# A change to a kernel

A Trainium2 kernel in Tile. Each change is traced through the code before it is run; then its result is given, and at the end why.

## The inputs

From the reference program:

~~~python
D_MODEL = 1024
BATCH = 1
SEQ = 256
DEPTH = 2
CHUNK = 64
Q_BLOCK = 128
MEM_LEN = 256
A_HEADS = 8
A_HEAD_DIM = 64
A_LEFT_CHUNKS = 8
A_BAND = (A_LEFT_CHUNKS + 1) * CHUNK
A_REL_MIN = -(CHUNK - 1)
A_REL_MAX = 256
A_REL_SIZE = A_REL_MAX - A_REL_MIN + 1
B_HEADS = 8
B_Q_LORA = 384
B_KV_LORA = 256
B_NOPE = 64
B_ROPE = 32
B_V = 64
ROPE_BASE = 10000.0
C_HEADS = 8
C_HEAD_DIM = 64
N_BRANCHES = 3
BRANCH_WIDTH = 512
A_COLS = 3 * A_HEADS * A_HEAD_DIM
B_COLS = B_Q_LORA + B_KV_LORA + B_ROPE
C_COLS = 3 * C_HEADS * C_HEAD_DIM
GATE_COLS = N_BRANCHES * D_MODEL
IN_COLS = A_COLS + B_COLS + C_COLS + C_HEADS + GATE_COLS
XA_HEADS = 4
XA_HEAD_DIM = 128
FFN_HIDDEN = ((8 * D_MODEL // 3 + 255) // 256) * 256
LN_EPS = 1e-5
RMS_EPS = 1e-6
HEAD_DIM = 64
SB_HEADS = 4
DIL_HEADS = 4
HGRN_HEADS = 4
HGRN_DK = 128
HGRN_DV = 128
SB_WIDTH = SB_HEADS * HEAD_DIM
DIL_WIDTH = DIL_HEADS * HEAD_DIM
HGRN_WIDTH = HGRN_HEADS * HGRN_DV
HGRN_KDIM = HGRN_HEADS * HGRN_DK
D_FF = 2816
def setup_inputs(seed=0):
    out = dict(first_inputs(seed))
    for name, value in second_inputs(seed + 1).items():
        if name != "x":
            out[name + "_2"] = value
    return out
def setup_inputs(seed=0):
    import zlib
    import numpy as np
    out = dict(_drawn_inputs(seed))
    spreads = {}
    factors = {'b_gate': 8.0,
     'b_q_norm': 8.0,
     'b_kv_norm': 8.0,
     'q_norm_g_2': 22.615,
     'k_norm_g_2': 8.0,
     'hgrn_norm_g_2': 6.507,
     'hgrn_lb_logits_2': 7.207}
    for name, (base, spread) in spreads.items():
        noise = np.random.default_rng([zlib.crc32(name.encode()), seed]).standard_normal(out[name].shape)
        drawn = base * np.exp(spread * noise) if base else spread * noise
        out[name] = __import__('jax').numpy.asarray(drawn.astype(out[name].dtype))
    for name, factor in factors.items():
        out[name] = (out[name] * factor).astype(out[name].dtype)
    return out
~~~

## The kernel

This version passes the check below. Parts that the changes do not touch are left out, as marked.

~~~python
import math
from collections import deque
from contextlib import ExitStack
import numpy as np
import concourse.bass as bass
from concourse import mybir
F32 = mybir.dt.float32
F32R = mybir.dt.float32r
U8 = mybir.dt.uint8
AF = mybir.ActivationFunctionType
ALU = mybir.AluOpType
AX = mybir.AxisListType
L = 2
# ... lines 14 to 28 left out
ORDER = (3, 4, 1, 0, 5, 2, 6)
LAST = (0, 1)
RING = 7
BUFS = {"raw": 3, "bc": 3, "mr": 2, "X": 2, "S0": 12, "S1": 11, "T": 4, "s": 9}
NBITS = 7
def _chunks(w, n, kc):
    l, k, full = w.shape
    a = w.reshape(l, k // (128 * kc), kc, 128, full // n, n).transpose(0, 4, 1, 3, 2, 5)
    return np.ascontiguousarray(a).reshape(l, full // n, k // (128 * kc), 128, kc * n)
def _gate_up(g, u):
    l, k, f = g.shape
    both = np.concatenate([g.reshape(l, k, f // 256, 256), u.reshape(l, k, f // 256, 256)], axis=3)
    return _chunks(both.reshape(l, k, 2 * f), 512, 2)
def _constants():
# ... lines 43 to 46 left out
    c["ident"] = np.eye(128, dtype=f)
# ... lines 48 to 53 left out
    c["masks"] = m
# ... lines 55 to 63 left out
    inv = 10000.0 ** (-np.arange(32, dtype=f) * 2.0 / 64)
    ang = np.arange(256, dtype=f)[:, None] * inv.astype(f)[None, :]
    c["rope"] = np.stack([np.cos(ang), np.sin(ang)], axis=1).astype(f).reshape(2, 128, 2, 32)
    c["invf"] = (10000.0 ** (-np.arange(16, dtype=f) / 16)).astype(f).reshape(1, 16)
    return c
def _layout(inp):
    g = {n: np.asarray(a) for n, a in inp.items()}
# ... lines 71 to 90 left out
    o["x"] = g["x"].reshape(S, D)
    o["mem"] = g["mem"].reshape(S, D)
    o["pos"] = g["positions"].reshape(S, 1)
    o["c"] = g["c_2"]
    for n in ("ln_mix_g", "ln_mix_b", "ln_xa_g", "ln_xa_b", "ln_ffn_g", "ln_ffn_b", "b_gate", "b_forget", "b_q_norm",
              "b_kv_norm", "q_norm_g_2", "k_norm_g_2", "hgrn_norm_g_2", "hgrn_lb_logits_2"):
# ... lines 97 to 106 stand in the diff
        }
        for t in range(2):
            for n, b in (("X", BUFS["X"]), ("S", BUFS[f"S{t}"]), ("T", BUFS["T"]), ("s", BUFS["s"])):
                self.pools[f"{n}{t}"] = pool(f"{n}{t}", b)
            self.pools[f"m{t}"] = pool(f"m{t}", 1, space=bass.MemoryType.PSUM)
            self.pools[f"a{t}"] = pool(f"a{t}", 3, space=bass.MemoryType.PSUM)
        self.t = 0
        self.dram = ctx.enter_context(tc.tile_pool(name="dram", bufs=1, space=bass.MemoryType.DRAM))
        self.n = 0
        self.state = {}
        self.side = [deque(), deque()]
        self.spare, self.deep, self.lag, self.loads = False, 0, LAG, 0
    def probe(self, name, ap):
        if self.probes and name in self.probes:
            self.nc.sync.dma_start(self.probes[name], ap)
# ... lines 122 to 128 stand in the diff
        return t
    def ps(self, tag="a"):
        return self.tile(tag, [128, 512])
    def small(self, n):
        return self.tile("s", [128, 12])[:, :n]
# ... lines 134 to 147 stand in the diff
        return task
    def advance(self, task):
        try:
            next(task[0])
        except StopIteration as e:
            task[1], task[2] = e.value, True
            self.side[self.t].remove(task)
    def pump(self):
        for task in list(self.side[self.t]):
            self.advance(task)
    def done(self, task):
        while not task[2]:
# ... lines 160 to 172 left out
    def mm3(self, ps, x, kt, w, off, n, first, last):
        nc = self.nc
        xh, xl = x[0][kt // 4][:, kt % 4, :], x[1][kt // 4][:, kt % 4, :]
        wh, wl = w[0][:, off:off + n], w[1][:, off:off + n]
        nc.tensor.matmul(ps, xh, wh, start=first, stop=False)
        nc.tensor.matmul(ps, xl, wh, start=False, stop=False)
        nc.tensor.matmul(ps, xh, wl, start=False, stop=last)
    def wide(self, x, aps, n, kc):
        ps = self.ps("m")
        cs = aps.shape[0]
        for c in range(cs):
            w = yield ("w", aps[c], kc * n)
# ... lines 185 to 189 left out
    def narrow(self, x, kts, ap, acc, first, last):
        rows = ap.rearrange("(k p) n -> k p n", p=128)
        kts = list(kts)
        while kts:
            n = 2 if last and len(kts) == 2 else 1
            ws = []
            for kt in kts[:n]:
                ws.append((kt, (yield ("w", rows[kt], 1024))))
            for h in range(2):
                for kt, w in ws:
                    self.mm3(acc[h], x, kt, w, h * 512, 512, first and kt == ws[0][0], last and kt == kts[-1])
            kts, first = kts[n:], False
            self.pump()
    def split(self, ps, n, to=None, at=0):
# ... lines 204 to 209 left out
    def blocks_T(self, src, n):
        ps = self.ps()
        for j in range(n):
            self.nc.tensor.transpose(ps[:, j * 128:(j + 1) * 128], src[:, j * 128:(j + 1) * 128], self.ident)
        return ps
    def transposed(self, src, n):
        parts = [self.split(self.blocks_T(src[:, b * 128:], min(4, n - b)), min(4, n - b) * 128) for b in range(0, n, 4)]
        return [p[0] for p in parts], [p[1] for p in parts]
    def rstd(self, v, n, scale, eps):
        nc = self.nc
        a, r = self.small(n), self.small(n)
        nc.vector.tensor_scalar(a, v, scale, eps, op0=ALU.mult, op1=ALU.add)
        nc.gpsimd.tensor_tensor(r, a, self.mhalf[:, :n], op=ALU.pow)
        return r
    def layer_norm(self, x, acc, gb):
        nc = self.nc
        z = self.tile("X", [128, D])
        st, mv = self.small(12), self.small(2)
        for h in range(2):
            c = slice(h * 512, h * 512 + 512)
            nc.vector.scalar_tensor_tensor(z[:, c], x[:, c], ALPHA, acc[h], op0=ALU.mult, op1=ALU.add)
# ... lines 231 to 233 left out
        for h in range(2):
            c = slice(h * 512, h * 512 + 512)
            nc.vector.scalar_tensor_tensor(z[:, c], z[:, c], mv[:, 0:1], gb[0][:, c], op0=ALU.subtract, op1=ALU.mult)
            nc.vector.scalar_tensor_tensor(z[:, c], z[:, c], r, gb[1][:, c], op0=ALU.mult, op1=ALU.add)
        return z
    def modulated(self, x, sc, sh):
        nc = self.nc
        h, ms = self.tile("X", [128, D]), self.small(2)
        for i in range(2):
            c = slice(i * 512, i * 512 + 512)
            nc.scalar.activation(h[:, c], x[:, c], AF.Square, scale=D ** -0.5, accum_out=ms[:, i:i + 1])
        m, r = self.small(1), self.small(1)
        nc.gpsimd.tensor_scalar(m, ms[:, 0:1], RMS_EPS, None, op0=ALU.add)
        nc.gpsimd.tensor_tensor(m, m, ms[:, 1:2], op=ALU.add)
        nc.gpsimd.tensor_tensor(r, m, self.mhalf[:, :1], op=ALU.pow)
        parts = []
        for i in range(2):
# ... lines 251 to 254 left out
            for j in range(4):
                k, b = slice(i * 4 + j, i * 4 + j + 1), slice(j * 128, j * 128 + 128)
                if j < MS:
                    nc.scalar.activation(y[:, b], ps[:, b], AF.Identity, scale=sc[:, k], bias=sh[:, k])
                else:
                    nc.vector.tensor_scalar(y[:, b], ps[:, b], sc[:, k], sh[:, k], op0=ALU.mult, op1=ALU.add)
# ... lines 261 to 264 left out
            parts.append((hi, lo))
        return [p[0] for p in parts], [p[1] for p in parts]
    def gated_add(self, x, acc, g):
        nc = self.nc
        y = self.tile("X", [128, D])
        for i in range(2):
            c = slice(i * 512, i * 512 + 512)
            nc.vector.tensor_tensor(y[:, c], acc[i], g[:, c], op=ALU.mult)
            nc.vector.tensor_tensor(y[:, c], y[:, c], x[:, c], op=ALU.add)
        return y
    def ffn(self, x, gu, dn, exps=False):
        nc = self.nc
        acc, todo = None, None
        ng = FH // 256
        def down(h, j):
            yield from self.narrow(h, range(2), dn[j * 256:j * 256 + 256], acc, j == 0, j == ng - 1)
        for j in range(ng):
            if self.t == 0:
# ... lines 283 to 289 stand in the diff
            if todo is not None:
                yield from down(todo, j - 1)
            todo = self.transposed(a[:, 256:], 2)
# ... lines 293 to 300 stand in the diff
        for b in range(0, nh, n):
            ps = self.ps()
            g = list(range(b, b + n))
            for i, h in enumerate(g):
                for u in range(t + 1):
                    o = (i * (t + 1) + u) * 128
                    self.nc.tensor.matmul(ps[:, o:o + 128], qT(h), kT(u, h), start=True, stop=True)
            yield g, ps
    def values(self, t, g, p, v, o, dv):
        nc = self.nc
        ps = self.blocks_T(p, 4)
        pT = self.tile("T", [128, 512])
        nc.scalar.copy(pT, ps)
        steps = [(i, u) for i in range(len(g)) for u in range(t + 1)]
        for i, u in sorted(steps, key=lambda k: k[::-1]) if dv < 128 else steps:
            h = g[i]
            b, r, c = (i * (t + 1) + u) * 128, h * dv % 128, h * dv // 128 * 128
            nc.tensor.matmul(o[r:r + dv, c:c + 128], v(u, h), pT[:, b:b + 128], start=u == 0, stop=u == t)
    def exponentials(self, t, nh, qT, kT, scale, bias=None, mult=None):
        nc = self.nc
        nk = 128 * (t + 1)
        for g, ps in self.scores(t, nh, qT, kT):
# ... lines 323 to 327 left out
            if bias is not None:
                nc.vector.scalar_tensor_tensor(s3, p3, scale, bias(g), op0=ALU.mult, op1=ALU.add)
                nc.vector.tensor_reduce(mx, s3, axis=AX.X, op=ALU.max, negate=True)
                src, sc, mb = s, 1.0, mx
            else:
                nc.vector.tensor_reduce(mx, p3, axis=AX.X, op=ALU.max, negate=True)
                mb = self.small(n)
                nc.vector.tensor_scalar(mb, mx, scale, None, op0=ALU.mult)
                src, sc = ps, scale
            for i, h in enumerate(g):
                c = slice(i * nk, (i + 1) * nk)
                if mult is None:
                    nc.scalar.activation(s[:, c], src[:, c], AF.Exp, bias=mb[:, i:i + 1], scale=sc, accum_out=sums[:, i:i + 1])
                else:
                    nc.scalar.activation(s[:, c], src[:, c], AF.Exp, bias=mb[:, i:i + 1], scale=sc)
                    nc.vector.scalar_tensor_tensor(s[:, c], s[:, c], 1.0, mult, op0=ALU.mult, op1=ALU.mult, accum_out=sums[:, i:i + 1])
# ... lines 344 to 346 left out
    def softmax(self, t, nh, qT, kT, v, dv, scale, bias=None, mult=None):
        o, last = None, None
        for g, s in self.exponentials(t, nh, qT, kT, scale, bias, mult):
            yield
            if last:
                o = o or self.ps()
                self.values(t, *last, v, o, dv)
                yield
            last = g, s
        o = o or self.ps()
        self.values(t, *last, v, o, dv)
        yield
        return o
    def attention(self, t, nh, qT, kT, v, dv, scale, **k):
        o = yield from self.softmax(t, nh, qT, kT, v, dv, scale, **k)
# ... lines 362 to 366 left out
    def copied(self, ps, tag="T", n=512):
# ... lines 368 to 377 left out
        self.qz[t] = self.tile("E", [128, 1024]).rearrange("p (a b) -> p a b", a=8)
# ... lines 379 to 381 left out
    def wide_heads(self, src, nh, w):
        nc = self.nc
        out = []
        for b in range(0, nh, 4):
            ps = self.ps()
            for j in range(4):
                nc.tensor.transpose(ps[:w, j * 128:(j + 1) * 128], src[:, (b + j) * w:(b + j + 1) * w], self.ident)
            t = self.tile("S", [128, 4, 128])
            nc.scalar.copy(t.rearrange("p a b -> p (a b)")[:w, :], ps[:w, :])
            out.append(t)
        return out
    def rope(self, eng, x1, x2, cs, nh, half):
# ... lines 394 to 397 left out
        for o, i, m in ((0, x1, cos), (1, x2, sin), (2, x2, cos), (3, x1, sin)):
            eng.tensor_tensor(p[o], i, m, op=ALU.mult)
        eng.tensor_tensor(x1, p[0], p[1], op=ALU.subtract)
        eng.tensor_tensor(x2, p[2], p[3], op=ALU.add)
    def rms_cols(self, ps, n, g):
        nc = self.nc
        y, sq, ms = self.copied(ps, n=n), self.tile("T", [128, 512]), self.small(1)
        nc.scalar.activation(sq[:, :n], y[:, :n], AF.Square, accum_out=ms)
# ... lines 406 to 408 left out
    def softplus_parts(self, out, z):
        nc = self.nc
        nc.scalar.activation(out, z, AF.Abs)
        nc.scalar.activation(out, out, AF.Exp, scale=-1.0)
        nc.scalar.activation(out, out, AF.Ln, bias=1.0)
# ... lines 414 to 418 left out
        ps = self.ps()
# ... lines 420 to 426 left out
    def mixer(self, l, t, xT):
        nc, io, st = self.nc, self.io, self.state[l]
# ... lines 429 to 433 left out
        def gates(n):
            if t == 0:
                st["bg", n] = self.row(io["b_gate"][l, n])
            out = []
            for h in range(2):
                ps = yield from self.wide(xT, main[6 + 2 * n + h], 512, 2)
                g = self.tile("S", [128, 512])
# ... lines 441 to 448 stand in the diff
                ps = yield from self.wide(y, io["w_branch"][l * 3 + n, h], 512, 2)
                m = merged[:, h * 512:h * 512 + 512]
                if n == 0:
                    nc.vector.tensor_tensor(m, ps, gs[h], op=ALU.mult)
                else:
                    nc.vector.tensor_tensor(gs[h], ps, gs[h], op=ALU.mult)
                    nc.gpsimd.tensor_tensor(m, m, gs[h], op=ALU.add)
        q = self.copied((yield from self.wide(xT, main[0], 512, 2)))
        self.queries(t, self.blocks_T(q, 4), 4, 0)
        k = self.copied((yield from self.wide(xT, main[1], 512, 2)))
# ... lines 459 to 463 left out
        st["av", t] = self.copied((yield from self.wide(xT, main[2], 512, 2)), "S")
        rel = st["rel"]
        ya = self.beside(self.attention(
            t, 8, lambda h: self.qz[t][:, h, :], lambda u, h: st["ak", u][:, h // 2, :],
            lambda u, h: st["av", u][:, h * 64:h * 64 + 64], 64, 0.125,
            bias=lambda g: rel[g[0] // 4][:, g[0] % 4:g[0] % 4 + len(g), :128 * (t + 1)][:, :, ::-1]))
        ga = yield from gates(0)
        if t == 0:
            st["bf"] = self.row(io["b_forget"][l], 8, "c_bf")
            st["gq"] = self.tile("bc", [128, D])
# ... lines 474 to 476 left out
        ps = yield from self.wide(xT, io["w_b0"][l, 0], 424, 2)
        kr, z = self.tile("kr", [128, 32]), self.small(8)
        nc.vector.tensor_copy(kr, ps[:, 384:416])
        nc.vector.tensor_tensor(z, ps[:, 416:424], st["bf"], op=ALU.add)
        cq = self.rms_cols(ps, 384, st["gq"])
        cqT = self.transposed(cq, 3)
        ps = yield from self.wide(xT, io["w_b1"][l, 0], 256, 4)
        ckvT = self.transposed(self.rms_cols(ps, 256, st["gkv"]), 2)
        yield from branch(0, self.done(ya), ga)
        q = self.tile("E", [128, 1024])[:, :768]
        for g in range(3):
            ps = yield from self.wide(cqT, io["w_uq"][l, g], 256, 3)
# ... lines 489 to 491 left out
        k = self.tile("E", [128, 1024])[:, :768]
        k3 = k.rearrange("p (a b) -> p a b", a=8)
        v = self.tile("S", [128, 8, 64])
        for g in range(2):
            ps = yield from self.wide(ckvT, io["w_ukv"][l, g], 512, 2)
# ... lines 497 to 505 left out
        yb = self.beside(self.attention(
            t, 8, lambda h: bqT[h // 4][:96, h % 4, :], lambda u, h: st["bk", u][h // 4][:96, h % 4, :],
            lambda u, h: st["bv", u][:, h, :], 64, 96 ** -0.5, bias=lambda g: self.mask(self.masks[:, 0], t, len(g))))
        F = self.forget(st, t, z)
        qa, ka = (self.tile("E", [128, 1024])[:, :528].rearrange("p (a b) -> p a b", a=8) for _ in range(2))
# ... lines 511 to 514 left out
        ps = yield from self.wide(xT, main[3], 512, 2)
        nc.scalar.copy(qa[:, :, 0:64], ps.rearrange("p (a b) -> p a b", a=8))
        ps = yield from self.wide(xT, main[4], 512, 2)
        nc.scalar.copy(ka[:, :, 0:64], ps.rearrange("p (a b) -> p a b", a=8))
        st["cv", t] = self.copied((yield from self.wide(xT, main[5], 512, 2)), "S")
        cqT2 = self.wide_heads(qa.rearrange("p a b -> p (a b)"), 8, 66)
        st["ck", t] = self.wide_heads(ka.rearrange("p a b -> p (a b)"), 8, 66)
        yc = self.beside(self.attention(
            t, 8, lambda h: cqT2[h // 4][:66, h % 4, :], lambda u, h: st["ck", u][h // 4][:66, h % 4, :],
            lambda u, h: st["cv", u][:, h * 64:h * 64 + 64], 64, 0.125, bias=lambda g: self.mask(self.masks[:, 1], t, len(g))))
# ... lines 525 to 531 left out
        acc = [self.ps(), self.ps()]
        yield from self.narrow(mT, range(8), io["w_mo"][l], acc, True, True)
        return acc
    def rel_bias(self, l):
        nc, src = self.nc, self.io["rel"]
        out = []
        for i in range(2):
            b = self.tile("E", [128, 1024]).rearrange("p (a b) -> p a b", a=4)
            nc.sync.dma_start(b, bass.AP(tensor=src.tensor, offset=(l * 8 + i * 4) * 384, ap=[[1, 128], [384, 4], [1, 256]]))
# ... lines 541 to 544 left out
        nc, st = self.nc, self.state[l]
        st["memT"] = []
        for u in range(2):
            m = self.tile("E", [128, D])
            nc.sync.dma_start(m, self.io["mem"][u * 128:(u + 1) * 128, :])
            hi, lo = (self.tile("E", [128, D], F32R) for _ in range(2))
# ... lines 551 to 556 left out
        nc, io, st = self.nc, self.io, self.state[l]
        ps = [self.ps(), self.ps()]
# ... lines 559 to 571 left out
    def cross(self, l, t, x):
        nc, io, st = self.nc, self.io, self.state[l]
# ... lines 574 to 582 left out
        parts = list(self.exponentials(1, 4, lambda h: qT[:, h, :], lambda u, h: st["xk", u][:, h, :], 128 ** -0.5))
# ... lines 584 to 591 left out
        acc = [self.ps(), self.ps()]
# ... lines 593 to 595 left out
        st = self.state[l]
# ... lines 597 to 599 left out
    def first(self, t):
        nc, io = self.nc, self.io
# ... lines 602 to 604 left out
        for l in range(L):
            self.state.setdefault(l, {})
            xT = self.transposed(x, 8)
            acc = yield from self.mixer(l, t, xT)
            x = self.layer_norm(x, acc, self.norms(l, t, "mix"))
            self.probe(f"mix{l}{t}", x)
            acc = yield from self.cross(l, t, x)
            x = self.layer_norm(x, acc, self.norms(l, t, "xa"))
            self.probe(f"xa{l}{t}", x)
            acc = yield from self.ffn(self.transposed(x, 8), io["w_gu0"][l], io["w_dn0"][l], l < L - 1)
# ... lines 615 to 617 left out
    def mod_units(self):
        nc, io = self.nc, self.io
# ... lines 620 to 623 left out
        for l in range(L):
            mod = self.tile("c", [128, 72])
# ... lines 626 to 628 left out
                    raw, d = self.tile("mr", [128, 512]), slice(i * 512, i * 512 + 512)
# ... lines 630 to 646 left out
        st = self.state["second", l]
# ... lines 648 to 653 left out
    def lower_bounds(self):
        nc, io = self.nc, self.io
# ... lines 656 to 669 left out
        for l in range(L):
            lb, a, om, c, ca, off = (self.tile("c", [128, 4]) for _ in range(6))
# ... lines 672 to 690 left out
    def hgrn_parts(self, l, t, qs, ps_z):
        nc = self.nc
        a, c, ca, om, off = self.lb[l]
# ... lines 694 to 707 left out
        nc.scalar.activation(lp, lp, AF.Exp, scale=-1.0)
        nc.scalar.activation(lp, lp, AF.Ln, bias=1.0)
# ... lines 710 to 716 left out
    def hgrn(self, l, t, qs, ps_z):
        qT, kT, G = yield from self.hgrn_parts(l, t, qs, ps_z)
        yield
        nc, st = self.nc, self.state["second", l]
        v4 = lambda x: x.rearrange("p (a b) -> p a b", a=4)
        AT = self.tile("S", [128, 512])
        ps = self.ps()
# ... lines 724 to 726 left out
        nc.vector.tensor_tensor(v4(AT), v4(ps), self.ident.unsqueeze(1).to_broadcast([128, 4, 128]), op=ALU.mult)
# ... lines 728 to 752 left out
        nc.scalar.activation(e, G, AF.Exp)
        nc.vector.tensor_tensor(e, e, qT, op=ALU.mult)
        ps = self.ps()
# ... lines 756 to 759 left out
    def stick(self, t, kT, v):
        nc, o, last = self.nc, None, None
        nk = 128 * (t + 1)
        for g, ps in self.scores(t, 4, lambda h: self.qz[t][:, h, :], kT):
            n = len(g)
            z, a, T = self.tile("T", [128, 512]), self.tile("T", [128, 512]), self.tile("T", [128, 512])
            nc.vector.scalar_tensor_tensor(z.rearrange("p (a b) -> p a b", a=n), ps.rearrange("p (a b) -> p a b", a=n), 0.125,
                                           self.mask(self.mask2, t, n), op0=ALU.mult, op1=ALU.add)
            self.softplus_parts(a, z)
            nc.vector.scalar_tensor_tensor(a, z, 0.0, a, op0=ALU.max, op1=ALU.add)
            for i in range(n):
                c = slice(i * nk, (i + 1) * nk)
                nc.vector.tensor_tensor_scan(T[:, c][:, ::-1], self.ones[:, :nk], a[:, c][:, ::-1], 0.0, op0=ALU.mult, op1=ALU.add)
            nc.vector.tensor_tensor(z, z, T, op=ALU.subtract)
            nc.scalar.activation(z, z, AF.Exp)
            yield
            if last:
                o = o or self.ps()
                self.values(t, *last, v, o, 64)
                yield
            last = g, z
        o = o or self.ps()
        self.values(t, *last, v, o, 64)
        yield
        return o
    def normed_heads(self, t, ps, g):
# ... lines 786 to 790 left out
        nc.vector.tensor_reduce(r, sq, axis=AX.X, op=ALU.add)
# ... lines 792 to 796 left out
    def mixer2(self, l, t, xT):
        nc, io, st = self.nc, self.io, self.state["second", l]
        w = io["w_in2"][l]
        if t == 0:
            for n, src, k in (("qg", "q_norm_g_2", 64), ("kg", "k_norm_g_2", 64), ("hg", "hgrn_norm_g_2", 128)):
                st[n] = self.row(io[src][l], k, f"c_{n}")
        k2, v2 = (self.tile("S", [128, 512]) for _ in range(2))
# ... lines 804 to 810 left out
        def hgrn_all(qs, z):
            A = yield from self.hgrn(l, t, qs, z)
            while ("ih", t) not in st:
# ... lines 814 to 821 left out
            for h in range(4):
                s = slice(h * 128, h * 128 + 128)
                nc.scalar.activation(yh[:, s], o[:, s], AF.Square, accum_out=ms[:, h:h + 1])
            r = self.rstd(ms, 4, 1.0 / 128, RMS_EPS)
            while ("gs", t) not in st:
                yield
            for h in range(4):
                s = slice(h * 128, h * 128 + 128)
                nc.vector.scalar_tensor_tensor(yh[:, s], o[:, s], r[:, h:h + 1], st["gs", t][:, s], op0=ALU.mult, op1=ALU.mult)
            return self.transposed(yh, 4)
        def dilated():
            o = yield from self.softmax(
                t, 4, lambda h: self.qz[t][:, 4 + h, :], lambda u, h: st["k2", u][:, 256 + h // 2 * 128:256 + h // 2 * 128 + 128],
                lambda u, h: st["v2", u][:, 256 + h * 64:256 + h * 64 + 64], 64, 0.125,
                bias=lambda g: self.mask(self.dil[:, 0], t, len(g)), mult=self.dil[:, 1] if t else self.dil[:, 1, 128:])
            self.split(o, 256, y, 256)
        def sticks():
            o = yield from self.stick(t, lambda u, h: st["k2", u][:, h // 2 * 128:h // 2 * 128 + 128],
                                      lambda u, h: st["v2", u][:, h * 64:h * 64 + 64])
            self.split(o, 256, y, 0)
        def group(n):
# ... lines 843 to 851 stand in the diff
            elif n == 1:
                nc.scalar.copy(v2[:, :256], ps[:, :256])
                qd = self.normed_heads(t, ps[:, 256:], st["qg"])
                self.queries(t, self.blocks_T(qd, 2), 2, 4)
            elif n == 2:
                nc.scalar.copy(v2[:, 256:], ps[:, 256:])
# ... lines 858 to 860 left out
            elif n == 0:
                p = self.blocks_T(self.copied(ps), 4)
                self.queries(t, p, 2, 0)
                nc.scalar.copy(k2[:, :256], p[:, 256:])
                tasks["s"] = self.beside(sticks())
            elif n == 5:
# ... lines 867 to 875 stand in the diff
        for n in ORDER:
            yield from group(n)
        parts = {}
        acc = [self.ps(), self.ps()]
        for i in LAST:
# ... lines 881 to 886 left out
            yield from self.narrow((p[0] * 2, p[1] * 2), range(4 * i, 4 * i + 4), io["w_out2"][l], acc, i == LAST[0], i == LAST[1])
        return acc
    def masks2(self):
        nc, io = self.nc, self.io
        b = self.tile("E", [128, 1024])
        self.mask2, self.dil = b[:, 0:256], b[:, 256:768].rearrange("p (m k) -> p m k", m=2)
        self.rope_cs = b[:, 768:896].rearrange("p (t m k) -> p t m k", t=2, m=2)
        nc.sync.dma_start(self.mask2, io["masks"][2])
        nc.sync.dma_start(self.dil, io["dil"].rearrange("m p k -> p m k"))
        nc.sync.dma_start(self.rope_cs, io["rope"].rearrange("t p m k -> p t m k"))
    def second(self, t, x):
        io = self.io
        for l in range(L):
            self.state.setdefault(("second", l), {})
            for i in range(3):
                sh, sc, g = self.mods_of(l, t, i)
                h = self.modulated(x, sc, sh)
                if i == 1:
                    acc = yield from self.mixer2(l, t, h)
                else:
                    n = 1 + i // 2
                    acc = yield from self.ffn(h, io[f"w_gu{n}"][l], io[f"w_dn{n}"][l])
                x = self.gated_add(x, acc, g)
                self.probe(f"second{l}{i}{t}", x)
        return x
    def thread(self, t):
        x = yield from self.first(t)
# ... lines 914 to 916 left out
    def position_rope(self):
        nc, io = self.nc, self.io
# ... lines 919 to 928 left out
        for step in (4096.0, 1.0):
            period = 2 * math.pi * step
            nc.vector.tensor_scalar(k, a, 1.0 / period, big, op0=ALU.mult, op1=ALU.add)
            nc.vector.tensor_scalar(k, k, -big, None, op0=ALU.add)
            for part in _parts(step):
                nc.vector.scalar_tensor_tensor(a, k, -part, a, op0=ALU.mult, op1=ALU.add)
# ... lines 935 to 937 left out
        nc.vector.scalar_tensor_tensor(b, b, -2 * math.pi, a, op0=ALU.mult, op1=ALU.add)
        nc.vector.tensor_scalar(cs[:, :, 0, :], b, math.pi / 2, pi_, op0=ALU.add, op1=ALU.min)
        nc.vector.tensor_scalar(cs[:, :, 1, :], a, pi_, -pi_, op0=ALU.min, op1=ALU.max)
        nc.vector.tensor_scalar(cs[:, :, 0, :], cs[:, :, 0, :], -pi_, None, op0=ALU.max)
        nc.scalar.activation(cs, cs, AF.Sin)
        return cs
    def setup(self):
        nc, io = self.nc, self.io
# ... lines 946 to 952 left out
    def setup_later(self):
        io = self.io
        self.tri = self.const([128, 128], io["tri"])
        self.masks = self.const([128, 2, 256], io["masks"][0:2].rearrange("m p k -> p m k"))
        self.posrope = self.position_rope()
        self.lb = self.lower_bounds()
        lev = self.tile("mr", [128, 512])
        self.lev = self.tile("c", [128, NBITS, 128], U8)
        for i in range(0, NBITS, 4):
            n = min(4, NBITS - i)
            if i:
                lev = self.tile("mr", [128, 512])
            self.nc.sync.dma_start(lev[:, :n * 128].rearrange("p (m k) -> p m k", m=n), io["lev"][i:i + n].rearrange("m p k -> p m k"))
            self.nc.vector.tensor_copy(self.lev[:, i:i + n, :].rearrange("p m k -> p (m k)"), lev[:, :n * 128])
    def run(self, until=None):
        self.setup()
        ahead, behind = self.thread(0), self.thread(1)
        queue, count, passed, seen = deque(), 0, 0, 0
        def step(g, v):
            self.t = int(g is behind)
# ... lines 973 to 978 left out
        want = step(ahead, None)
        other = None
        def follow(n):
            nonlocal other, seen
            while other is not None:
                if other[0] == "sync" and seen < passed:
                    seen += 1
                    other = step(behind, None)
                elif other[0] == "w" and len(queue) > n:
                    ap, w = queue.popleft()
                    assert str(other[1]) == str(ap)
                    other = step(behind, w)
                else:
                    break
        while want is not None and (until is None or count < until):
            if want[0] == "sync":
                follow(0)
                passed += 1
                want = step(ahead, None)
                continue
            w = self.weight(want[1], want[2])
            if want[0] == "w":
                queue.append((want[1], w))
            if count == 1:
                other = step(behind, None)
            if count == 8:
                self.setup_later()
            want = step(ahead, w)
            follow(self.lag)
            count += 1
            if self.spare:
                next(self.units, None)
# ... lines 1011 to 1016 stand in the diff
    out = []
    for _ in range(9):
        e = math.floor(math.log2(float(rest))) - 6
        unit = Fraction(2) ** e
        p = (rest // unit) * unit
        out.append(float(p))
        rest -= p
    return out
def kernel(**inputs):
    import concourse.bacc as _bacc
    import concourse.tile as _tile
    from concourse.bass_utils import run_bass_kernel_spmd as _run
    arrays = _layout(inputs)
    nc = _bacc.Bacc("TRN2", target_bir_lowering=False, num_devices=1)
    io = {n: nc.dram_tensor(f"in_{n}", a.shape, mybir.dt.from_np(a.dtype), kind="ExternalInput").ap() for n, a in arrays.items()}
    out = nc.dram_tensor("out_0", (S, D), F32, kind="ExternalOutput").ap()
    with _tile.TileContext(nc) as tc, ExitStack() as ctx:
        Program(ctx, tc, io, out).run()
    r = _run(nc, [{f"in_{n}": a for n, a in arrays.items()}], core_ids=[0])
    return r.results[0]["out_0"].reshape(1, S, D)
~~~

## The check

Each version is built for the chip and then run in the instruction-level simulator with its race detector on. The run must end, and the outputs must be finite and agree with the reference within bounds. A version can fail by a data race, a semaphore race, a deadlock, NaN or inf, wrong values, a read of memory that it has not written, or a refusal by the build. The simulator fills memory that was never written with NaN and refuses most reads of bytes that still belong to an earlier tile. Tile gives a tile its slot at its first write; tiles of one tag take their slots in the order in which the code first writes them, while other ready work may be reordered; a deadlock over slots is found when the kernel is built. The race detector takes semaphore waits and drains, with what follows from them, as order. Queue order serves between TensorE's matmuls and transposes, except in the row-tile case below; on another engine it does not order a compute instruction's write after an earlier compute instruction's read, whatever the distance. It also counts as data races, when nothing orders them, two engines on one PSUM bank and 32-partition quadrant, reads included; two matmuls from different row tiles of one tiling mode into one bank and quadrant; and two Pool instructions in which different Q7 cores both read or both write the same 16 partitions, the cores being counted from each operand's start partition. A wait on an engine's compute instruction covers its earlier compute instructions. Most reads of SBUF or PSUM bytes last written under another tensor's name are refused, padding included.

## Change 1, to the kernel above

~~~diff
--- before.py
+++ after.py
@@ -97,10 +97,335 @@
         o[n] = g[n]
     o.update(_constants())
     return {n: np.ascontiguousarray(a) for n, a in o.items()}
+SETS = {AF.Exp: "natural_log_exp_and_others", AF.Ln: "natural_log_exp_and_others", AF.Silu: "silu_and_others",
+        AF.Sigmoid: "sigmoid_and_others", AF.Sin: "trig_and_small"}
+NEXT = {
+    "PE": {"PE": 150, "ACT": 202, "DVE": 202, "POOL": 300, "SP": 300},
+    "ACT": {"PE": 55, "ACT": 0, "DVE": 32, "POOL": 100, "SP": 100},
+    "DVE": {"PE": 55, "ACT": 35, "DVE": 0, "POOL": 100, "SP": 100},
+    "POOL": {"PE": 60, "ACT": 40, "DVE": 35, "POOL": 0, "SP": 100},
+    "SP": {"PE": 135, "ACT": 95, "DVE": 95, "POOL": 130, "SP": 100},
+}
+OVERLAP = {"PE": 0, "ACT": 95, "DVE": 83, "POOL": 0, "SP": 0}
+TABLE = 1300
+class Op:
+    __slots__ = ("i", "eng", "name", "call", "args", "kw", "dur", "slot", "deps", "succ", "tiles", "set", "late", "start",
+                 "wait", "ready", "nbytes")
+class Tile:
+    __slots__ = ("pool", "seq", "uses", "left", "slot", "end", "ops", "make", "place", "last")
+class Recorder:
+    def __init__(self, nc):
+        self.nc, self.ops, self.tiles, self.pools, self.areas, self.masks = nc, [], {}, {}, {}, {}
+        self.psum, self.sketch = set(), _Sketch()
+        for attr, name in (("tensor", "PE"), ("scalar", "ACT"), ("vector", "DVE"), ("gpsimd", "POOL"), ("sync", "SP")):
+            setattr(self, attr, Engine(self, getattr(nc, attr), name))
+    def tile(self, pool, tag, bufs, shape, dt, name):
+        ap = self.sketch.tile(shape, dt, name)
+        if pool.space == bass.MemoryType.PSUM:
+            self.psum.add(ap.tensor.name)
+        return self.own(ap, tag, bufs, (pool, shape, dt, name))
+    def own(self, ap, pool, bufs, make):
+        t = Tile()
+        t.make, t.place = make, None
+        q = self.pools.setdefault(pool, [bufs, []])
+        t.pool, t.seq, t.uses, t.left, t.slot, t.end, t.ops = pool, len(q[1]), 0, 0, None, 0, []
+        q[1].append(t)
+        self.tiles[ap.tensor.name] = t
+        return ap
+    def area(self, ap):
+        key = (ap.offset, tuple(map(tuple, ap.ap)), ap.tensor.name in self.psum)
+        if key not in self.masks:
+            (pitch, parts), *dims = key[1]
+            p0, off = divmod(ap.offset, pitch) if pitch else (0, ap.offset)
+            cols = [off]
+            for step, n in dims:
+                if step:
+                    cols = [c + step * k for c in cols for k in range(n)]
+            m = 0
+            for c in set(c // 8 for c in cols):
+                m |= 1 << c
+            self.masks[key] = (0, 127, -1) if key[2] else (p0, p0 + parts - 1, m)
+        return self.masks[key]
+    slow = ("mr",)
+    def add(self, engine, name, args, kw):
+        op = Op()
+        op.i, op.eng, op.name, op.call, op.args, op.kw = len(self.ops), engine.name, name, getattr(engine.real, name), args, kw
+        aps = [a for a in args if isinstance(a, bass.AP)]
+        out = [aps[0]] + [kw[k] for k in ("accum_out",) if kw.get(k) is not None]
+        src = aps[1:] + [v for k, v in kw.items() if k != "accum_out" and isinstance(v, bass.AP)]
+        if name == "copy_predicated" or kw.get("start") is False:
+            src.append(out[0])
+        deps, op.tiles = set(), []
+        for ap, write in [(a, False) for a in src] + [(a, True) for a in out]:
+            n = ap.tensor.name
+            if n in self.tiles:
+                if self.tiles[n] not in op.tiles:
+                    op.tiles.append(self.tiles[n])
+                area = self.area(ap)
+            elif n in self.areas or write and n.startswith("mod"):
+                area = (0, 127, -1)
+            else:
+                continue
+            hist = self.areas.setdefault(n, [])
+            for a, w, i in hist:
+                if (w or write) and i != op.i and a[0] <= area[1] and area[0] <= a[1] and a[2] & area[2]:
+                    deps.add(i)
+            if write:
+                hist[:] = [h for h in hist if not (area[0] <= h[0][0] and h[0][1] <= area[1] and not h[0][2] & ~area[2])]
+            hist.append((area, write, op.i))
+        op.deps, op.succ = sorted(deps), []
+        op.dur, op.nbytes = self.cost(op, name, out[0], src, kw)
+        op.slot = max(op.dur - OVERLAP[op.eng], 40)
+        op.set = SETS.get(kw.get("func", args[2] if name == "activation" else None))
+        for t in op.tiles:
+            t.uses += 1
+            t.ops.append(op.i)
+        self.ops.append(op)
+    def cost(self, op, name, out, src, kw):
+        n = 1
+        for step, k in list(out.ap)[1:]:
+            n *= k
+        wide = n
+        for a in src[:1]:
+            k = 1
+            for _, c in list(a.ap)[1:]:
+                k *= c
+            wide = max(n, k)
+        if op.eng == "PE":
+            return (4.7 + 0.4406 * n, 0) if src[1].dtype == F32R else ((1 if name == "transpose" else 2) * FP32, 0)
+        if op.eng == "SP":
+            parts = out.ap[0][1] if out.tensor.name in self.tiles else src[0].ap[0][1]
+            return 60, 4 * n * parts
+        if op.eng == "ACT":
+            ptr = sum(isinstance(kw.get(k), bass.AP) for k in ("scale", "bias"))
+            return 186 + 0.833 * wide + 80 * ptr + (90 if kw.get("accum_out") is not None else 0), 0
+        if op.eng == "POOL":
+            if name == "memset":
+                return 200 + wide, 0
+            return (400 if n == 1 else 700 + 2 * wide), 0
+        acc = 83 if kw.get("accum_out") is not None else 0
+        psum = any(a.tensor.name in self.psum for a in src + [out])
+        if name == "tensor_copy" and not psum:
+            return 150 + 0.53 * wide, 0
+        if name == "tensor_scalar" and not psum:
+            return 190 + 0.57 * wide + acc, 0
+        if name == "tensor_tensor_scan":
+            return 130 + 2.1 * wide, 0
+        if name == "copy_predicated":
+            return 200 + 1.04 * wide, 0
+        return (wide + 151) / 0.96 + acc, 0
+    def plan(self):
+        import heapq
+        ops = self.ops
+        for op in ops:
+            for d in op.deps:
+                ops[d].succ.append(op.i)
+        first = {}
+        for bufs, q in self.pools.values():
+            for t in q:
+                if t.ops:
+                    first.setdefault(t.ops[0], []).append(t)
+        for bufs, q in self.pools.values():
+            q[:] = sorted((t for t in q if t.ops), key=lambda t: t.ops[0])
+            for k, t in enumerate(q):
+                t.seq = k
+        reuse = {}
+        for bufs, q in self.pools.values():
+            for k in range(bufs, len(q)):
+                for j in q[k - bufs].ops:
+                    reuse.setdefault(j, []).append(q[k].ops[0])
+        total = sum(op.slot for op in ops if op.eng == "PE")
+        for op in ops:
+            op.late = total
+        total = 0
+        for op in ops:
+            if op.eng == "PE":
+                op.late = total
+                total += op.slot
+        for op in reversed(ops):
+            lat = NEXT[op.eng]
+            for j in op.succ:
+                s = ops[j]
+                v = s.late - op.dur - (lat[s.eng] if s.eng != op.eng else 0)
+                if op.eng == "SP":
+                    v -= 2500 + op.nbytes / 200
+                if v < op.late:
+                    op.late = v
+            for j in reuse.get(op.i, ()):
+                if ops[j].i > op.i and ops[j].late - op.dur < op.late:
+                    op.late = ops[j].late - op.dur
+        engines = ("PE", "ACT", "DVE", "POOL", "SP")
+        ready = {e: [] for e in engines}
+        free = {e: 0.0 for e in engines}
+        state = {p: [0, [(0.0, k) for k in range(b)], {}] for p, (b, q) in self.pools.items()}
+        events, n = [], 0
+        def push(t, kind, x):
+            nonlocal n
+            n += 1
+            heapq.heappush(events, (t, n, kind, x))
+        for op in ops:
+            op.wait, op.ready = len(op.deps), 0.0
+            if not op.wait:
+                push(0.0, 0, op)
+        for bufs, q in self.pools.values():
+            for t in q:
+                t.left, t.slot = t.uses, None
+        dma, table, order, busy = 0.0, None, [], {e: False for e in engines}
+        parked, later, progress = {}, [], 0.0
+        def room(op):
+            need = {}
+            for t in first.get(op.i, ()):
+                s, k = state[t.pool], need.get(t.pool, 0)
+                need[t.pool] = k + 1
+                if s[0] + k != t.seq or len(s[1]) <= k or sorted(s[1])[k][0] > now:
+                    parked.setdefault(t.pool, []).append(op)
+                    if s[0] + k == t.seq and len(s[1]) > k:
+                        push(sorted(s[1])[k][0], 1, t.pool)
+                    return False
+            return True
+        now = 0.0
+        preload = []
+        while events:
+            now = events[0][0]
+            touched = set()
+            while events and events[0][0] <= now:
+                _, _, kind, x = heapq.heappop(events)
+                if kind == 0:
+                    early = min(x.late - 40000, max(30000, x.late - 700000)) if x.tiles and x.tiles[0].pool in self.slow or x.tiles and x.tiles[0].pool[0] == "c" else x.late - 40000
+                    if x.eng == "SP" and early > progress:
+                        heapq.heappush(later, (early, x.i, x))
+                        continue
+                    heapq.heappush(ready[x.eng], (x.late, x.i, x))
+                    touched.add(x.eng)
+                elif kind == 1:
+                    for op in parked.pop(x, ()):
+                        heapq.heappush(ready[op.eng], (op.late, op.i, op))
+                        touched.add(op.eng)
+                else:
+                    touched.add(x)
+            again = True
+            while again:
+                again = False
+                for e in engines:
+                    if free[e] > now:
+                        continue
+                    q, held = ready[e], []
+                    op = None
+                    while q:
+                        k = heapq.heappop(q)
+                        if not room(k[2]):
+                            continue
+                        if e == "ACT" and k[2].set and table != k[2].set:
+                            held.append(k)
+                            if len(held) < 12:
+                                continue
+                            break
+                        op = k[2]
+                        break
+                    if held and (op is None or held[0][0] + TABLE < op.late):
+                        if op is not None:
+                            held.append((op.late, op.i, op))
+                        held.sort()
+                        want = held[0][2].set
+                        preload.append((now, len(order), want))
+                        table = want
+                        free[e] = now + TABLE
+                        push(free[e], 2, e)
+                        for k in held:
+                            heapq.heappush(q, k)
+                        continue
+                    for k in held:
+                        heapq.heappush(q, k)
+                    if op is None:
+                        continue
+                    op.start = now
+                    order.append(op)
+                    if e == "PE" and op.late > progress:
+                        progress = op.late
+                        while later and later[0][0] <= progress:
+                            x = heapq.heappop(later)[2]
+                            heapq.heappush(ready["SP"], (x.late, x.i, x))
+                    free[e] = now + op.slot
+                    push(free[e], 2, e)
+                    end = now + op.dur
+                    if e == "SP":
+                        dma = max(now + 1900, dma) + op.nbytes / 260
+                        end = dma
+                    for t in first.get(op.i, ()):
+                        s = state[t.pool]
+                        t.slot = heapq.heappop(s[1])[1]
+                        s[0] += 1
+                        if t.pool in parked:
+                            push(now, 1, t.pool)
+                    for t in op.tiles:
+                        t.left -= 1
+                        t.end = max(t.end, end + (165 if e == "PE" else 0) + 50)
+                        if not t.left:
+                            heapq.heappush(state[t.pool][1], (t.end, t.slot))
+                            push(t.end, 1, t.pool)
+                    for j in op.succ:
+                        s = ops[j]
+                        v = (now + op.slot if e == "PE" else end) if s.eng == e != "SP" else end + NEXT[e][s.eng]
+                        s.ready = max(s.ready, v)
+                        s.wait -= 1
+                        if not s.wait:
+                            push(s.ready, 0, s)
+                    again = True
+        assert len(order) == len(ops), (len(order), len(ops))
+        self.preload = preload
+        return order, now
+    def emit(self, tc):
+        order, self.time = self.plan()
+        place, k = {}, 0
+        self.held = {}
+        def real(v, op):
+            if not isinstance(v, bass.AP) or v.tensor.name not in self.tiles:
+                return v
+            t = self.tiles[v.tensor.name]
+            if t.place is None:
+                pool, shape, dt, name = t.make
+                t.place, t.last = pool.tile(shape, dt, tag=f"{t.pool}_{t.slot}", name=name), {}
+                self.fresh.append(t)
+            return bass.AP(tensor=t.place.tensor, offset=v.offset, ap=[list(d) for d in v.ap])
+        with tc.manual_schedule():
+            for n, op in enumerate(order):
+                while k < len(self.preload) and self.preload[k][1] <= n:
+                    self.nc.scalar.preload_act_table_set(self.preload[k][2])
+                    k += 1
+                self.fresh = []
+                args = [real(v, op) for v in op.args]
+                ins = op.call(*args, **{a: real(v, op) for a, v in op.kw.items()})
+                for t in self.fresh:
+                    before = self.held.get((t.pool, t.slot))
+                    for e, i in (before.last if before else {}).items():
+                        tc.add_manual_dep(ins.ins, i, mybir.DependencyInfo(
+                            mybir.DependencyClass.Sync, mybir.DependencyReason.ANTI), reason="place")
+                    self.held[t.pool, t.slot] = t
+                for t in op.tiles:
+                    t.last[op.eng] = ins.ins.name
+class _Sketch:
+    def __init__(self):
+        import concourse.bacc as bacc
+        import concourse.tile as tile
+        self.nc = bacc.Bacc("TRN2", target_bir_lowering=False, num_devices=1)
+        self.tc = tile.TileContext(self.nc)
+        self.tc.__enter__()
+        self.pool = self.tc.alloc_tile_pool(name="sketch", bufs=1)
+    def tile(self, shape, dt, name):
+        return self.pool.tile(shape, dt, tag=name, name=name)
+class Engine:
+    def __init__(self, rec, real, name):
+        self.rec, self.real, self.name = rec, real, name
+    def __getattr__(self, op):
+        return lambda *a, **k: self.rec.add(self, op, a, k)
+FP32 = 110
 class Program:
     def __init__(self, ctx, tc, io, out, probes=None):
-        self.tc, self.nc, self.io, self.out, self.probes = tc, tc.nc, io, out, probes
-        pool = lambda n, b, **k: ctx.enter_context(tc.tile_pool(name=n, bufs=b, **k))
+        self.tc, self.nc, self.io, self.out, self.probes = tc, Recorder(tc.nc), io, out, probes
+        self.bufs = {}
+        def pool(n, b, **k):
+            self.bufs[n] = b
+            return ctx.enter_context(tc.tile_pool(name=n, bufs=1, **k))
         self.pools = {
             "raw": pool("raw", BUFS["raw"]), "wh": pool("wh", RING), "wl": pool("wl", RING), "bc": pool("bc", BUFS["bc"]), "mr": pool("mr", BUFS["mr"]),
             "c": pool("c", 1), "E": pool("E", 2 * NE), "kr": pool("kr", 2),
@@ -122,7 +447,7 @@
     def tile(self, tag, shape, dt=F32):
         self.n += 1
         tag = tag if tag in self.pools else f"{tag}{self.t}"
-        return self.pools[tag].tile(shape, dt, tag=tag if tag != "c" else f"c{self.n}", name=f"{tag}_{self.n}")
+        return self.nc.tile(self.pools[tag], tag if tag != "c" else f"c{self.n}", self.bufs[tag], shape, dt, f"{tag}_{self.n}")
     def const(self, shape, ap, dt=F32):
         t = self.tile("c", shape, dt)
         self.nc.sync.dma_start(t, ap)
@@ -134,14 +459,9 @@
     def row(self, ap, n=D, tag=None):
         self.n += 1
         pool = self.pools["c" if tag else "bc"]
-        t = pool.tile([128, n], F32, tag=tag or "bc", name=f"row_{self.n}")
+        t = self.nc.tile(pool, tag or "bc", 1 if tag else BUFS["bc"], [128, n], F32, f"row_{self.n}")
         self.nc.sync.dma_start(t, ap.partition_broadcast(128))
         return t
-    def exp_next(self, after):
-        self.behind(self.nc.scalar.preload_act_table_set("natural_log_exp_and_others"), after)
-    def behind(self, later, earlier):
-        self.tc.add_manual_dep(later.ins, earlier.ins.name, mybir.DependencyInfo(
-            mybir.DependencyClass.NoSync, mybir.DependencyReason.SCHED_ONLY), reason="order")
     def beside(self, gen):
         task = [gen, None, False]
         self.side[self.t].append(task)
@@ -283,7 +603,7 @@
                 self.spare, self.deep, self.lag = True, NE, DEEP
             ps = yield from self.wide(x, gu[j], 512, 2)
             a = self.tile("T", [128, 512])
-            silu = nc.scalar.activation(a[:, :256], ps[:, :256], AF.Silu)
+            nc.scalar.activation(a[:, :256], ps[:, :256], AF.Silu)
             nc.vector.tensor_tensor(a[:, 256:], a[:, :256], ps[:, 256:], op=ALU.mult)
             if acc is None:
                 acc = [self.ps(), self.ps()]
@@ -293,8 +613,6 @@
         if self.t == 0:
             self.spare = False
         yield from down(todo, ng - 1)
-        if self.t and exps:
-            self.exp_next(silu)
         return acc
     def scores(self, t, nh, qT, kT):
         n = 4 // (t + 1)
@@ -441,8 +759,7 @@
                 nc.vector.tensor_tensor(g, ps, st["bg", n][:, h * 512:h * 512 + 512], op=ALU.add)
                 out.append(g)
             for g in out:
-                last = nc.scalar.activation(g, g, AF.Sigmoid)
-            self.exp_next(last)
+                nc.scalar.activation(g, g, AF.Sigmoid)
             return out
         def branch(n, y, gs):
             for h in range(2):
@@ -843,9 +1160,7 @@
             ps = yield from self.wide(xT, w[n], 512, 2)
             if n == 3:
                 st["qs", t] = self.tile("T", [128, 512])
-                silu = nc.scalar.activation(st["qs", t], ps, AF.Silu)
-                if t:
-                    self.exp_next(silu)
+                nc.scalar.activation(st["qs", t], ps, AF.Silu)
             elif n == 4:
                 tasks["h"] = self.beside(hgrn_all(st["qs", t], ps))
                 self.pump()
@@ -867,9 +1182,7 @@
                 st["ih", t] = self.copied(ps, "S")
             else:
                 gs = self.tile("S", [128, 512])
-                silu = nc.scalar.activation(gs, ps, AF.Silu)
-                if t == 0 or ORDER[-1] != 6:
-                    self.exp_next(silu)
+                nc.scalar.activation(gs, ps, AF.Silu)
                 g3 = gs.rearrange("p (a b) -> p a b", a=4)
                 nc.vector.tensor_tensor(g3, g3, st["hg"].unsqueeze(1).to_broadcast([128, 4, 128]), op=ALU.mult)
                 st["gs", t] = gs
@@ -1011,6 +1324,7 @@
                 if count % 6 == 0:
                     next(self.units, None)
         follow(0)
+        self.nc.emit(self.tc)
 def _parts(step):
     from fractions import Fraction
     rest = Fraction(6283185307179586476925286766559, 10 ** 30) * Fraction(step)
~~~

### Trace

1. Hunks in order.
 - (a) After `_layout`: cost tables, `Op`, `Tile`, `Recorder`, `_Sketch` and `Engine`. `Program.nc` becomes a `Recorder`, and every pool opens with `bufs=1`, the old counts going to `self.bufs`.
 - (b) `tile` records a sketch tile: tags `raw`, `wh`, `X0`, `T1`, `a0` and so on.
 - (c) `row` does the same for `bc` and `c_*`; `exp_next` and `behind` go.
 - (d) `ffn`, `gates` and `group` (3 and 6) lose the kept results and the `exp_next` calls.
 - (e) `run` ends with `self.nc.emit(self.tc)`.

2. Names. Do the removed helpers leave a user behind? The printed uses are in `ffn`, two spots of `group` and `gates`, and all are in the diff. `Recorder.add` returns nothing, and no printed caller now keeps a result. Inside `emit`, `self.nc.scalar.preload_act_table_set` uses the recorder's real `nc`, a method the old version called too. `self.fresh` is set before the first `real` call. Closed for the printed lines.

3. Space. A tile lands at tag `f"{t.pool}_{t.slot}"` in a pool of one buffer per tag. T0 had 4 slots sized to the largest tile; it now has T0_0 to T0_3, each sized to its own largest tile, so no larger. PSUM: m0, m1 at 1 and a0, a1 at 3 give 2 + 6 = 8 tags, one bank each, which is the 8 banks of the Trainium skill's PSUM page. The sketch context belongs to another `Bacc`, is entered but not exited, and none of its instructions are emitted. Closed.

4. Order of dependent operations. A recorded access gets an area of partitions plus a bitmask of 8-element column blocks. `if (w or write) and i != op.i and a[0] <= area[1] ...` covers read after write, write after read and write after write. A write prunes the entries it covers. Does pruning lose an order? The writer already depends on the pruned entries, since the loop adds them before `hist[:] =`, so later operations inherit them. Coarse blocks only add edges. A negative step (`[::-1]`) gives `off + step*k`, and a zero step is skipped. Closed.

5. PSUM order. `self.masks[key] = (0, 127, -1) if key[2]` makes every PSUM access the whole tile. Matmuls into one bank therefore stay in recorded order, start flags included. In `values` with t = 1, heads 0 and 1 go to rows 0 and 64, different quadrants, u = 0 for both before u = 1. That sequence is unchanged, so no `first_mm` clears another open sum. Two readers on ACT and DVE get no edge in the plan (`modulated` may read one `ps` from both), but emission goes through Tile, which serializes same-bank pairs of two engines within a tensor. Closed.

6. DRAM. A write to a tensor whose name starts with `mod` opens an area, and later reads find `n in self.areas`. The lines that use that tensor are left out. Inputs are only read.

7. Slots. `room` requires `s[0] + k == t.seq` and a slot whose time has passed. A slot returns to the heap when `t.left` reaches 0, that is, when all uses of its tile are already in `order`. For T1 with 4 slots, tiles 0 to 3 take slots at time 0.0, and tile 4 waits for a tile with no uses left. Emission then creates the new tile after the old tile's last use. The manual dependencies add a wait on the old tile's last instruction per engine, except between two matmuls or PE transposes.

8. A hole? `first` holds only `t.ops[0]`. Can a later recorded operation on the tile start before that one, with no slot check? Only if it does not depend on it, so it must write disjoint blocks. Places:
 - `modulated`, the two Squares into `h`: both write `ms`, columns 0 and 1 of one 8-column block, so the second depends on the first. Closed.
 - `v2` from groups 1 and 2: each reads `ps` of tag m, which has one slot, so group 1's copy is planned before group 2's matmuls start. The halves of `merged` and the parts of `q` and `v` are fed by the same tag. Closed.
 - `yh` in `hgrn_all`: `ms` serializes it. Closed.
 - `layer_norm` and `gated_add`, second halves: X has 2 slots. With x and the new tile the count is 2, the tile before being finished long before the accumulators are. Closed in practice.
 - `stick`: scan i = 1 writes `T[:, c]` beside scan i = 0 with no edge. If scan 0 is parked because T1 is full, scan 1 has no `first` entry and `room` returns True.

9. Following the `stick` case. `t.slot` is read in `emit`, after `plan` has finished, so no tag reads None. If scan 1 comes early in `order`, its tile is placed in the slot that scan 0 later took. That is harmful only if the former tile in that slot still has a use after scan 1: then the new tile's write precedes an old use, which can be a slot deadlock at build. When scan 0 waits only for a slot's time, or for an engine, the old uses are already in `order` and nothing breaks. For t = 1, group 2 holds z1, z2 and a2, with `qs` (tag T) possibly live and `pT` coming; T2 then needs the fourth or fifth slot. The plan is deterministic, but the times come from left-out operations as well, so the page alone cannot show whether scan 0 finds the heap empty. Possible, not established. `rope`'s `p[1]` has the same form; its allocation is left out.

10. Planner deadlock. Take the earliest recorded undone operation: its dependencies are done, earlier tiles of its pools are placed, and live tiles are those live in recorded order. If that order fits the buffer counts, it can go. SP operations parked in `later` need `progress >= early`, where early is at most `late - 40000`; a blocked PE operation has a late beyond its DMA's. A stall needs a jump of over 40000 ns in PE lates, while single PE operations cost about 220 ns. The output DMA has late = total, and the last PE operation sits a few µs below that. Closed as unlikely; a stall would trip the `assert`.

11. Wakeups. Parked operations wake when a slot frees, when `s[0]` advances, or at the slot's time; all three pushes are present. The held ACT loop pushes its entries back on both paths. Closed.

12. Activation tables. A set-bearing function with `table != set` gets a preload at `len(order)`, before the next emitted ACT instruction. Exp and Ln share `natural_log_exp_and_others`, as the Trainium skill's ScalarE page says. Square, Abs and Identity carry no set; that page lists identity and abs as filler in every set, and says a back-end pass puts a load before each activation needing one. Whether `silu_and_others` and `trig_and_small` are accepted names the Trainium skill does not say.

13. `real` rebuilds an AP from tensor, offset and pattern. U8 `lev` and F32R tiles keep their tile dtype; a view with a changed dtype would lose it, and the lines of `split` are left out.

14. Weighing. No printed line gives a certain fault. Values are held by the dependency areas, races by Tile's own tracking of the emitted order plus the added waits. The riskiest new access is the second scan into `T`, which no slot check covers; its failure would be a slot cycle at build. It is harmless when scan 0's slot has already been given up, which `room` normally finds. The forecast is a pass, with deadlock the first alternative.

Verdict before the run: it passes the check (chance of passing: 66 in 100).

### Result

The version deadlocked.

~~~text
DeadlockException: Deadlock detected!
Tile E_1216_149 (needed by I-150, InstMemset from kernel.py::397) is waiting for a slot of tag 'E_2' of pool 'E' (bufs=1); all of that tag's slots are held by E_57_145.
If the tiles on a line above must be live at the same time, raise bufs= for their tag or give some of them another tag.
  line 1347, in kernel: with _tile.TileContext(nc) as tc, ExitStack() as ctx:
~~~

## Trying a fix

The message says that E_1216, at the memset I-150, needs tag E_2 while E_57 still holds it. Steps 8 and 9 describe this hole but pursue it at the scan into T, not at an E tile. `first` files a tile only under `t.ops[0]`, so `room` tests no later operation. That memset is likely a later recorded write to blocks disjoint from the first one. Without an edge it is planned almost at time 0; `emit` then uses the slot that `ops[0]` took much later, and E_57 has uses still to come. The line `for t in first.get(op.i, ()):` in `room` sets this off. A repair can keep every use behind the tile's first operation. An edge made in `add` does so for E, T, X and `rope` tiles alike.

~~~diff
--- before.py
+++ after.py
@@ -162,4 +162,5 @@
                 if self.tiles[n] not in op.tiles:
                     op.tiles.append(self.tiles[n])
+                    deps.update(self.tiles[n].ops[:1])
                 area = self.area(ap)
             elif n in self.areas or write and n.startswith("mod"):
~~~

Every later use now enters `order` after the operation that took the slot, and a slot returns only after all uses, so emitted tiles of one tag cannot overlap. The edges point to earlier recorded operations, so they form no cycle. No space is added. The exception came at context exit, so emission and the table names went through. A race or wrong value hidden behind the slot check remains the main risk, then a planner stall. Chance of passing: 73 in 100.

The patched version passed the check.

The pass confirms that with every later use ordered behind a tile's first recorded operation the slot cycle is gone; the patched version was not run on a chip. It does not show which recorded line made the memset, which the try guessed to be a later write to disjoint blocks: the lines that record memsets are left out. The patch cures the fault. It gives up overlap between a tile's first operation and its disjoint later ones in the plan, such as the three loads of `masks2`.

## Why change 1 failed

The rule that decides: a tile of a one-buffer tag cannot be written while the tag's earlier tile still has a use to come. It comes from the message. Before the change no planner numbered the slots: Tile gave each tile its slot at its first write, whichever operation made it, and kept the tiles of one tag in code order.

On a chip. The build stops while the instructions are being ordered, so no program exists and nothing reaches a chip.

The trace in hindsight. Step 8 found the right hole ("`first` holds only `t.ops[0]`"), and step 9 described the exact failure, a slot cycle at build. Both then tested the hole mainly on operations chained to PSUM data or statistics, and step 9 settled on the second scan in `stick`. Operations with no recorded dependencies, which are ready at time 0.0, were not visited.

The printed code has such a case in pool `E`. `masks2` fills one tile by three DMAs into `b[:, 0:256]`, `b[:, 256:768]` and `b[:, 768:896]`. Their 8-column blocks are disjoint, so in the failing version no edge joins them, and only the first is checked by `room`.

Step 7's "Emission then creates the new tile after the old tile's last use" need not hold for a tile opened by an unchecked operation. Step 14's "which `room` normally finds" assumed the check that was missing, and its "riskiest new access", the second scan into `T`, was not the one that failed: the message names a memset in pool `E`. The patched version also guards the scan of step 9.

To carry over. When a planner hands out slots at a tile's first recorded operation but may reorder, check every operation that can be issued before that one, or order it behind that one, starting with memsets and DMAs that have no dependencies.
